# A change to a kernel

A Trainium2 kernel in raw Bass. Each change is traced through the code before it is run; then its result is given, and at the end why.

## The inputs

From the reference program:

~~~python
D_MODEL = 1024
BATCH = 1
SEQ = 512
DEPTH = 1
GRID_W = 64
CTX_LEN = 256
N_Q_HEADS = 8
N_KV_HEADS = 2
HEAD_DIM = 64
GROUP = N_Q_HEADS // N_KV_HEADS
ATTN_DIM = N_Q_HEADS * HEAD_DIM
KV_DIM = N_KV_HEADS * HEAD_DIM
CONV_DIM = D_MODEL - ATTN_DIM
MIX_DIM = ATTN_DIM + CONV_DIM
CONV_K = 3
OFF_K = ATTN_DIM
OFF_V = OFF_K + KV_DIM
OFF_B = OFF_V + KV_DIM
OFF_C = OFF_B + CONV_DIM
OFF_U = OFF_C + CONV_DIM
MIX_IN_DIM = OFF_U + CONV_DIM
D_FF = 2816
N_MOD = 9
ROPE_THETA = 10000.0
Q_BLOCK = 128
ATTN_SCALE = HEAD_DIM ** -0.5
EPS = 1e-6
D_MIX = D_MODEL
RET_HEADS = 4
RET_WIDTH = D_MIX // 2
RET_DK = RET_WIDTH // RET_HEADS
RET_DV = RET_WIDTH // RET_HEADS
GLA_HEADS = 4
GLA_WIDTH = D_MIX - RET_WIDTH
GLA_DV = GLA_WIDTH // GLA_HEADS
GLA_DK = GLA_DV // 2
GLA_RANK = 16
GLA_GATE_NORM = 16.0
CHUNK = 64
ROPE_BASE = 10000.0
N_KEYS = 128
N_EXPERTS = N_KEYS * N_KEYS
PEER_HEADS = 8
PEER_TOPK = 16
PEER_DQ = 256
PEER_BLOCK = 128
N_MOD_2 = 6
IN_COLS = sum(IN_SIZES)
def setup_inputs(seed=0):
    out = dict(first_inputs(seed))
    for name, value in second_inputs(seed + 1).items():
        if name != "x":
            out[name + "_2"] = value
    return out
def setup_inputs(seed=0):
    import zlib
    import numpy as np
    out = dict(_drawn_inputs(seed))
    spreads = {}
    factors = {'norm_ffn1': 4.836,
     'q_norm': 8.0,
     'k_norm': 8.0,
     'attn_out_norm': 3.888,
     'conv_out_norm': 3.896,
     'norm_ffn2': 5.283,
     'norm1_w_2': 5.11,
     'norm2_w_2': 4.561,
     'gla_gk_bias_f_2': 7.121,
     'gla_gk_bias_b_2': 7.716,
     'norm_f_w_2': 2.837}
    for name, (base, spread) in spreads.items():
        noise = np.random.default_rng([zlib.crc32(name.encode()), seed]).standard_normal(out[name].shape)
        drawn = base * np.exp(spread * noise) if base else spread * noise
        out[name] = __import__('jax').numpy.asarray(drawn.astype(out[name].dtype))
    for name, factor in factors.items():
        out[name] = (out[name] * factor).astype(out[name].dtype)
    return out
~~~

## The kernel

This version passes the check below. Parts that the changes do not touch are left out, as marked.

~~~python
from contextlib import ExitStack
import concourse.bass as bass
import numpy as np
from concourse import mybir
F32 = mybir.dt.float32
F32R = mybir.dt.float32r
U32 = mybir.dt.uint32
I32 = mybir.dt.int32
ALU = mybir.AluOpType
ACT = mybir.ActivationFunctionType
AX_X = mybir.AxisListType.X
ds = bass.ds
P = 128
D = 1024
# ... lines 15 to 17 left out
TC = T + C
# ... lines 19 to 23 left out
TILE = KD * P
SLOT = 4096
# ... lines 26 to 28 left out
MOD_COLS = 4 * P
# ... lines 30 to 36 left out
RET_SCALE = 128 ** -0.5
GLA_SCALE = 64 ** -0.5
CHUNK = 64
NCH = T // CHUNK
# ... lines 41 to 47 stand in the diff
for _name, _n in (("tokens", 6), ("ffn1_in", 44), ("ffn1_out", 16), ("q", 4), ("k", 1), ("v", 1), ("gb", 4), ("vT", 1),
                  ("gc", 4), ("u", 4), ("rope_q", 4), ("rope_k", 1), ("kdup", 2), ("scores", 32),
                  ("mix_out", 8), ("ffn2_in", 22), ("ffn2_out", 8), ("tokens2", 2), ("rq", 4), ("rk", 4),
                  ("rv", 8), ("rg", 4), ("gq", 2), ("gk", 2), ("gv", 8), ("gg", 4), ("lr", 1),
                  ("rope_r", 8), ("decay", 4), ("ret", 24), ("gla0", 9), ("gla1", 9), ("w_out", 8),
                  ("peer_q", 16), ("keys", 2), ("peer_s", 8), ("xb", 4), ("xtok", 4), ("rows", 2)):
    UNIT[_name] = _at
# ... lines 55 to 72 left out
ROWS = {}
# ... lines 74 to 82 left out
CONST = {}
# ... lines 84 to 89 left out
N_CONST = _at
# ... lines 91 to 97 left out
def constants():
    t = np.zeros((P, N_CONST), np.float32)
    def put(name, value):
        at, n = CONST[name]
# ... lines 102 to 126 left out
    for name, dim, place in (("pairs", HD, (p % 64) // 2), ("halves", 128, p % 64)):
        n = dim // 4
        inv = (np.float32(10000.0) ** (-np.arange(n, dtype=np.float32) / n)).astype(np.float32)
        ang = np.concatenate([(tok // 64).astype(np.float32)[:, None] * inv,
                              (tok % 64).astype(np.float32)[:, None] * inv], 1).T
        rope += [np.cos(ang)[place], np.sin(ang)[place]]
    dist = np.arange(N_DIST)[None, :] - 384 - p[:, None]
    return {"const": t, "dist": dist.astype(np.float32), "rope": np.concatenate(rope, 1).astype(np.float32)}
def grouped(inputs):
    out = {}
    for name in ("w_ada", "w_mod_2"):
# ... lines 138 to 143 stand in the diff
            return ctx.enter_context(nc.sbuf_tensor(name, [parts, cols], dt))
        def sb_split(name, cols):
            at = -(-nc.sbuf_base // 32) * 32
            return sb(name, cols), nc.alloc_sbuf_tensor_at(name + "_parts", [P, cols], F32R, offset=at)
        def pb(name, shape):
            return ctx.enter_context(nc.psum_tensor(name, shape, F32))
        def sem(name):
            return ctx.enter_context(nc.semaphore(name))
        acc = pb("acc", [P, 4, 512])
# ... lines 153 to 155 left out
        cst = sb("cst", N_CONST)
        resid = sb("resid", KD * TC)
        hid, hid_parts = sb_split("hid", 2 * KD * TC)
        wring, wring_parts = sb_split("wring", 2 * SLOT)
        modw = sb("modw", 2 * TILE)
        arena, arena_parts = sb_split("arena", 17148)
# ... lines 162 to 166 left out
        squares = sb("squares", 2 * TC)
        rstd = sb("rstd", TC)
        tmp = sb("tmp", TC)
# ... lines 170 to 174 left out
        modrows = sb("modrows", MOD_COLS)
        def c_(name, parts=P):
            at, n = CONST[name]
            return cst[0:parts, at:at + n]
        def v_(name, j=0, n=1):
            at = ROWS[name][0] + j
            return vec[:, at:at + n]
        ident, ones = c_("ident"), c_("ones")
# ... lines 183 to 205 left out
        def hi(at, *shape):
            n = int(np.prod(shape))
            v = hid[:, at:at + n]
            if len(shape) == 2:
                return v.rearrange("p (a b) -> p a b", a=shape[0])
            if len(shape) == 3:
                return v.rearrange("p (a b c) -> p a b c", a=shape[0], b=shape[1])
            return v
# ... lines 214 to 228 left out
        gq = modw[:, 0:2 * T].rearrange("p (a t) -> p a t", a=2)
        lr = modw[0:32, 2 * T:2 * T + TC]
        dist, cos_halves, sin_halves = hi(0, N_DIST), hi(1152, T), hi(1664, T)
        DX, DC = hi(3072, 2, N_DX), hi(4864, 2, N_DC)
        la = hi(6144, 2 * 2, TC).rearrange("p (d a) t -> p d a t", d=2)
        retP = hi(9216, 2, T)
        gG, gE, gkt, gS = ar(6144, 2, TC), ar(7680, 2, TC), ar(9216, 2, T), ar(10240, 2, NCH, P)
        gla_decay = dec[:, 48:64].rearrange("p (a c) -> p a c", a=2)
# ... lines 237 to 260 stand in the diff
        tok_loaded, tok2_loaded = sem("tok_loaded"), sem("tok2_loaded")
        const_loaded, vec_loaded = sem("const_loaded"), sem("vec_loaded")
        dist_loaded, keys_loaded = sem("dist_loaded"), sem("keys_loaded")
        w_loaded = [sem(f"w_loaded{i}") for i in range(W_RING)]
        w_high, w_ready = sem("w_high"), sem("w_ready")
        f_loaded = [sem(f"f_loaded{i}") for i in range(2)]
# ... lines 267 to 273 stand in the diff
        rows_zeroed, vec_turned, vec_ready, cond_ready = sem("rows_zeroed"), sem("vec_turned"), sem("vec_ready"), sem("cond_ready")
        sq_ready, sq_used, rstd_ready = sem("sq_ready"), sem("sq_used"), sem("rstd_ready")
        h_scaled, h_ready, x1_ready = sem("h_scaled"), sem("h_ready"), sem("x1_ready")
        silu_ready = sem("silu_ready")
        dve_step, act_step = sem("dve_step"), sem("act_step")
        normed = sem("normed")
        copied = sem("copied")
        negmax_ready, exp_ready, prob_ready = sem("negmax_ready"), sem("exp_ready"), sem("prob_ready")
        probT_ready, probT_act, probT_dve = sem("probT_ready"), sem("probT_act"), sem("probT_dve")
        o_ready, o_copied = sem("o_ready"), sem("o_copied")
        mods_ready, conv_ready = sem("mods_ready"), sem("conv_ready")
        pairs_loaded, halves_loaded = sem("pairs_loaded"), sem("halves_loaded")
        decay_abs, decay_exp, la_ready, ln_ready = sem("decay_abs"), sem("decay_exp"), sem("la_ready"), sem("ln_ready")
# ... lines 287 to 297 stand in the diff
        out_stored, inv_ready = sem("out_stored"), sem("inv_ready")
        block = ctx.enter_context(nc.Block())
        class Tally:
            def __init__(self):
                self.sq = self.job = self.step = 0
        def pairs(eng, steps, body, first=0):
            for s in range(first):
                body(s // 2, s % 2)
            if steps // 2 > first // 2:
# ... lines 307 to 311 left out
        def emptied(eng, u):
            eng.wait_ge(acc_free[u % 2], u // 2 + CREDIT)
        @block.tensor
        def _(pe):
# ... lines 316 to 381 left out
                nc.tensor.matmul(bank, c_("zero"), cst[:, 0:512], start=True, stop=True)
# ... lines 383 to 389 left out
            def ffn_in(name, width, halves, h_before, mods=False):
# ... lines 391 to 393 left out
                def step(i, blk):
                    for q in range(units):
                        sub, hf = q // halves, q % halves
                        u0 = base + q
                        b = 2 * (u0 % 2)
                        pe.wait_ge(acc_free[u0 % 2], i * halves + (u0 // 2 + 1))
                        for m in range(2):
# ... lines 401 to 403 left out
                            for k in range(KD):
                                if isinstance(i, int) and q == 0 and m == 0:
                                    pe.wait_ge(h_ready, h_before + k + 1)
                                at = slice(hf * width, (hf + 1) * width)
# ... lines 408 to 419 left out
            def ffn_out(name, width, halves, ff, uses, mods=False):
                base = UNIT[name]
                def step(i, p):
                    pe.wait_ge(f_loaded[p], i * 32 + (uses * 128 + 32))
                    for hf in range(halves):
                        u0 = base + p * halves + hf
                        b = 2 * (u0 % 2)
                        pe.wait_ge(acc_free[u0 % 2], i * halves + (u0 // 2 + 1))
                        for f in range(FT):
                            mm = product(acc[:, b, 0:width], Wf[:, p, f, :],
                                         ff[:, f, hf * width:(hf + 1) * width], f, FT - 1)
                        mm.then_inc(acc_ready, 1)
                    if mods:
                        mod_later(p, i + OUT_HALVES // 2, 1, i * 32 + 16 * (2 * FT + p + 1), stage=2 if isinstance(i, int) else 0)
# ... lines 434 to 565 left out
            for u in range(4):
                b = begin(UNIT["decay"] + u)
                at = (u // 2) * 256 + (u % 2) * P
# ... lines 569 to 596 left out
            for d in range(2):
# ... lines 598 to 608 left out
                for pr in range(2):
                    for hh in range(2):
                        h, at = 2 * pr + hh, pr * P + hh * 64
# ... lines 612 to 615 left out
                for pr in range(2):
                    b = begin(base + 3 + pr)
                    for c in range(NCH):
                        rows = slice(64 * (c % 2), 64 * (c % 2) + 64)
                        for hh in range(2):
                            h, at = 2 * pr + hh, pr * P + hh * 64
# ... lines 622 to 625 left out
                def gla_out(h):
                    emptied(pe, base + 5 + h)
                    for r in range(4):
                        nc.tensor.matmul(banks[h][:, r * P:(r + 1) * P], gv[:, r, h * P:(h + 1) * P],
                                         gP[:, h % 2, r * P:(r + 1) * P], start=(d == 0 and r == 0), stop=False,
                                         skip_group_check=True)
# ... lines 632 to 673 left out
            for t in range(4):
# ... lines 675 to 679 left out
                mm.then_inc(acc_ready, 1)
            for t in range(4):
                b = begin(UNIT["xtok"] + t)
                for j in range(KD):
                    mm = nc.tensor.transpose(acc[:, b + j // 4, (j % 4) * P:(j % 4 + 1) * P], x_[:, j, t * P:(t + 1) * P], ident)
                mm.then_inc(acc_ready, 1)
            pe.wait_ge(rowsrc_ready, 16)
            for w in range(2):
                b = begin(UNIT["rows"] + w)
                for j in range(KD):
                    mm = nc.tensor.matmul(acc[:, b + j // 4, (j % 4) * P:(j % 4 + 1) * P], rowsrc[:, (w * KD + j), :],
                                          ident, start=True, stop=True)
# ... lines 692 to 714 stand in the diff
            def link(ins):
                n.step += 1
                ins.then_inc(act_step, 1)
                act.wait_ge(act_step, n.step)
            def run(o, i, func, **kw):
                return nc.scalar.activation(o, i, func, **kw)
            def unit(u):
                act.wait_ge(acc_ready, u + 1)
                return 2 * (u % 2)
            def wide(b, cols=1024):
                return acc[:, b:b + 2, :].rearrange("p a n -> p (a n)")[:, 0:cols]
            def halves(o):
                return o.rearrange("p (a t) -> p a t", a=2)
            def stat(tiles, t, source, used=0, meanwhile=()):
                for j in range(tiles):
                    if n.sq >= 2:
                        act.wait_ge(sq_used, n.sq - 1)
                    run(sq[:, n.sq % 2, 0:t], source(j), ACT.Square).then_inc(sq_ready, 1)
# ... lines 733 to 764 left out
            def silus(name, width, halves, mods=False):
                base, s0, units = UNIT[name], TILE_OF[name], 2 * halves
                def step(i, w=None):
                    for q in range(units):
                        u0 = base + q
                        act.wait_ge(acc_ready, i * units + (u0 + 1))
                        run(sg[:, u0 % 2, 0:width], acc[:, 2 * (u0 % 2), 0:width], ACT.Silu).then_inc(silu_ready, 1)
                        if q % halves == halves - 1 and not (isinstance(i, int) and i == FT // 2 - 1):
                            for m in range(2):
                                high_part(s0 + W_RING + 2 * (q // halves) + m, i)
                        if mods:
                            group, source = i * 2 + (FIRST_GROUPS + (q + 1) // 2), w
                            if isinstance(i, int):
                                source = a["w_ada"] if group < ADA_GROUPS else a["w_mod_2"]
                            if source is a["w_mod_2"]:
                                group = group - ADA_GROUPS
                            mod_load(source, group, (q + 1) % 2, i * units + (FIRST_HALVES + q + 1))
# ... lines 782 to 795 left out
            at, rows = ROWS["conv_w"]
            act.dma_start(rows1[at:at + rows, :], a["conv_w"].rearrange("l k (j q) -> (l k j) q", q=P)).then_inc(vec_loaded, 16)
            for name in ("q_norm", "k_norm"):
                for hf in range(2):
                    at = ROWS[name][0]
# ... lines 801 to 835 left out
            def take(name, t, o, func=ACT.Copy, cols=T):
                u = UNIT[name] + t
                b = unit(u)
                src = acc[:, b, 0:T] if cols == T else acc[:, b:b + 2, 0:HALF]
                run(o, src, func).then_inc(acc_free[u % 2], 1)
# ... lines 841 to 869 left out
            for step in range(32 + 4):
# ... lines 871 to 885 left out
                if step >= 7 and (step - 7) % 4 == 0 or step == 35:
                    h = (step - 7) // 4
                    act.wait_ge(o_ready, h + 1)
                    rows = slice(64 * (h % 2), 64 * (h % 2) + 64)
                    run(mixT[rows, h // 2, :], misc[rows, :], ACT.Copy).then_inc(o_copied, 1)
            def heads(j):
                act.wait_ge(o_copied, 8)
                return mixT[:, j, :]
# ... lines 894 to 972 left out
            for h in range(4):
                def head(j, h=h):
                    act.wait_ge(o_copied, 9 + h)
                    return rq[:, h, :]
# ... lines 977 to 998 left out
            for h in range(4):
                act.wait_ge(gla_o, 4 + h + 1)
                run(og[:, h, :], banks[h], ACT.Copy).then_inc(o_copied, 1)
# ... lines 1002 to 1004 left out
            for h in range(4):
                def head(j, h=h):
                    act.wait_ge(o_copied, 13 + h)
                    return og[:, h, :]
                stat(1, T, head, 17 + h)
# ... lines 1010 to 1013 left out
            behind("w_out")
            shift(4, hi512r, lo512, ADA_TILES + 3 * KD, T, 3)
            for t in range(16):
# ... lines 1017 to 1028 stand in the diff
            for w, dst in enumerate((g2row, nfrow)):
# ... lines 1030 to 1060 stand in the diff
            n = Tally()
            V = nc.vector
            def link(ins):
                n.step += 1
                ins.then_inc(dve_step, 1)
                dve.wait_ge(dve_step, n.step)
            def unit(u):
                dve.wait_ge(acc_ready, u + 1)
                return 2 * (u % 2)
            def free(ins, u):
                ins.then_inc(acc_free[u % 2], 1)
            def wide(b, cols=1024):
                return acc[:, b:b + 2, :].rearrange("p a n -> p (a n)")[:, 0:cols]
# ... lines 1074 to 1078 left out
            def scale(norm, high, low, part, t, tile):
                kinds = ((0, 0, T), (1, T, TC))[:1 if t == T else 2]
                for j in range(KD + 1):
                    if j < KD:
                        for c, lo, up_to in kinds:
                            ins = V.scalar_tensor_tensor(low[:, j, lo:up_to], x_[:, j, lo:up_to], gain[:, norm, j, c:c + 1], rstd[:, lo:up_to],
                                                         ALU.mult, ALU.mult)
                        ins.then_inc(h_scaled, 1)
                    if j >= 1:
                        dve.wait_ge(h_high, 8 * norm + j)
                        for c, lo, up_to in kinds:
                            ins = V.scalar_tensor_tensor(part[:, j - 1, lo:up_to], low[:, j - 1, lo:up_to],
# ... lines 1091 to 1095 left out
            def modulation(stage, first, last, gain_of, half_of):
# ... lines 1097 to 1100 left out
                for norm, name, tile in gain_of:
                    ins = V.scalar_tensor_tensor(gain[:, norm], mod[:, tile:tile + KD, :], 1.0,
# ... lines 1103 to 1110 left out
            def swiglu(name, width, sides, done, mods=False):
                units, base = 2 * sides, UNIT[name]
                def step(i):
                    for q in range(units):
                        u0 = base + q
                        sub, hf = q // sides, q % sides
                        dve.wait_ge(silu_ready, i * units + (done + q + 1))
                        free(V.tensor_tensor(arena[:, ds(i * 2 * width * sides + (sub * sides + hf) * width, width)],
                                             sg[:, u0 % 2, 0:width], acc[:, 2 * (u0 % 2) + 1, 0:width], ALU.mult), u0)
                        if mods and q % 2 == 1:
                            mod_rows(misc[:, :], i * 2 + (FIRST_GROUPS + q // 2))
# ... lines 1122 to 1124 left out
            def residual(name, sides, ffn, mods=False):
                base = UNIT[name]
                def step(i, p):
                    for hf in range(sides):
                        u0 = base + p * sides + hf
                        dve.wait_ge(acc_ready, i * 2 * sides + (u0 + 1))
                        at, b = 0, 2 * (u0 % 2)
                        parts = [(0, 0, T)] if sides == 1 else [(0, 0, HALF)] if hf == 0 else [(0, HALF, T), (1, T, TC)]
                        for kind, lo, hi_ in parts:
                            x1 = resid[:, ds(i * 2 * TC + (p * TC + lo), hi_ - lo)]
                            ins = V.scalar_tensor_tensor(x1, acc[:, b, at:at + hi_ - lo],
                                                         halfg[:, ds(i * 4 + (16 * ffn + 2 * p + kind), 1)], x1,
                                                         ALU.mult, ALU.add)
                            at += hi_ - lo
                        free(ins, u0)
                    if mods and p == 1:
                        mod_rows(misc[:, :], i + OUT_HALVES // 2)
# ... lines 1142 to 1190 left out
            for t in range(5):
                width, dst = (T, qT[:, t, :]) if t < 4 else (TC, kT)
# ... lines 1193 to 1266 left out
            def take(name, t, o, src):
                u = UNIT[name] + t
                b = unit(u)
                free(V.tensor_copy(o, src(b)), u)
# ... lines 1271 to 1318 left out
            for d in range(2):
# ... lines 1320 to 1344 left out
                for pr in range(2):
                    if d == 0:
                        G4 = chunks(gG[:, pr, 0:T])
                        V.tensor_tensor(chunks(gE[:, pr, 0:T]), G4[:, :, CHUNK - 1:CHUNK].to_broadcast([P, NCH, CHUNK]), G4, ALU.subtract)
                        ins = V.tensor_tensor(gE[:, pr, T:TC], gG[:, pr, TC - 1:TC].to_broadcast([P, C]), gG[:, pr, T:TC], ALU.subtract)
                    else:
                        ins = V.tensor_tensor(gE[:, pr, :], gG[:, pr, :], la[:, d, pr, :], ALU.subtract)
# ... lines 1352 to 1361 left out
                for pr in range(2):
                    u = base + 3 + pr
                    b = unit(u)
                    for i in range(NCH - 1):
                        c = order[i]
                        ins = V.scalar_tensor_tensor(gS[:, pr, order[i + 1], :], gS[:, pr, c, :], gla_decay[:, pr, c:c + 1],
# ... lines 1368 to 1390 left out
            scale(4, hi512r, lo512, lo512r, T, ADA_TILES + 3 * KD)
            for t in range(1, 16, 2):
                take("peer_q", t, pq[:, t, :], lambda b: acc[:, b, :])
            for g in range(2):
                take("keys", g, kTr[:, 8 * g:8 * g + 8, :], lambda b: wide(b).rearrange("p (j n) -> p j n", j=8))
            for g in range(2):
                emptied(dve, UNIT["keys"] + g)
            for w in range(2):
# ... lines 1399 to 1498 stand in the diff
            def low_part(s, turn=0):
                pool.wait_ge(w_high, turn * W_RING + (s + 1))
                p, cols = s % W_RING, 32 if s == TILE_OF["w_out"] - 1 else P
                nc.gpsimd.tensor_tensor(Wlor[:, p, :, 0:cols], Wlo[:, p, :, 0:cols], Whir[:, p, :, 0:cols],
                                        ALU.subtract).then_inc(w_ready, 1)
            rounds = (TILE_OF["w_out"] - 1) // W_RING
            with pool.Fori(0, rounds) as turn:
                for s in range(W_RING):
# ... lines 1507 to 1534 stand in the diff
            def features(w):
                return w.rearrange("(k p) n -> p k n", p=P)
            def tile_load(s, w, col, cols=P, free=None):
                if free is None:
                    free = TILE_FREE[s]
                if not isinstance(free, int) or free > 0:
                    sp.wait_ge(acc_ready, free)
                sp.dma_start(Wlo[:, s % W_RING, :, 0:cols], features(w)[:, :, ds(col, cols)]).then_inc(w_loaded[s % W_RING], 16)
# ... lines 1543 to 1548 left out
                def step(i):
                    for f in range(2):
                        for m in range(2):
                            s = s0 + 2 * f + m
                            free = TILE_FREE[s] if isinstance(i, int) else i * 2 * halves + (UNIT[name] + (f - 1) * halves)
                            tile_load(s, w, i * 256 + (f * P + m * FF), free=free)
# ... lines 1555 to 1558 left out
                def step(i, p):
                    it = i * 2 + p
                    if isinstance(i, int):
                        sp.wait_ge(acc_ready, UNIT[name])
                    else:
                        sp.wait_ge(acc_ready, it * units + (UNIT[name] - units))
                    for m in range(2):
                        f = slice(11 * m, 11 * m + 11)
                        sp.dma_start(Wf[:, p, f, :], w.rearrange("(f p) n -> p f n", p=P)[:, f, ds(it * P, P)]).then_inc(f_loaded[p], 16)
# ... lines 1568 to 1572 left out
            for name in ("c", "c_ctx", "norm_ffn1", "norm_mix", "attn_out_norm", "conv_out_norm", "norm_ffn2",
                         "final_norm", "c_2", "c_ctx_2", "norm1_w_2", "norm2_w_2", "norm_f_w_2",
                         "gla_gk_bias_f_2", "gla_gk_bias_b_2"):
                at, rows = ROWS[name]
# ... lines 1577 to 1583 left out
            sp.wait_ge(acc_ready, UNIT["rope_q"])
            sp.dma_start(hid[:, 0:2 * T], a["rope"][:, 0:2 * T]).then_inc(pairs_loaded, 16)
            stage_load("mix_out", a["w_mix_out"][0])
            sp.wait_ge(acc_ready, UNIT["ffn2_in"])
            for r in range(2):
                sp.dma_start(tok2[:, r, :], a["ctx_2"][0][r * P:(r + 1) * P, :]).then_inc(tok2_loaded, 16)
# ... lines 1590 to 1592 left out
            sp.wait_ge(acc_ready, UNIT["rope_r"])
            sp.dma_start(hid[:, 1152:1152 + 2 * T], a["rope"][:, 2 * T:4 * T]).then_inc(halves_loaded, 16)
            sp.dma_start(dist, a["dist"]).then_inc(dist_loaded, 16)
            stage_load("w_out", a["w_out_2"][0])
            sp.wait_ge(acc_ready, UNIT["w_out"] + 1)
            for m, name in enumerate(("peer_k1_2", "peer_k2_2")):
                sp.dma_start(knat.rearrange("p (h m) n -> p h m n", m=2)[:, :, m, :],
                             a[name][0].rearrange("h n d -> n h d")).then_inc(keys_loaded, 16)
# ... lines 1601 to 1614 stand in the diff
    out = nc.dram_tensor("out", (1, T, D), F32, kind="ExternalOutput").ap()
    build(nc, aps, out)
    result = run_bass_kernel_spmd(nc, [arrays], core_ids=[0])
    return result.results[0]["out"]
~~~

## The check

Each version is built for the chip and then run in the instruction-level simulator with its race detector on. The run must end, and the outputs must be finite and agree with the reference within bounds. A version can fail by a data race, a semaphore race, a deadlock, NaN or inf, wrong values, a read of memory that it has not written, or a refusal by the build. The simulator fills memory that was never written with NaN and refuses most reads of bytes that still belong to an earlier tile.

## Change 1, to the kernel above

~~~diff
--- before.py
+++ after.py
@@ -41,7 +41,10 @@
 GATE_NORM = 16.0
 PEER_H, PEER_K, N_KEYS = 8, 16, 128
 SLOTS = PEER_H * PEER_K
-RING = 8
+N_HEADS = 4 * PEER_H
+N_PICKS = N_HEADS * PEER_K
+BATCH = 4
+SEARCH_PARTS = 14
 CREDIT = 2
 UNIT = {}
 _at = 0
@@ -138,6 +141,8 @@
         w = np.asarray(inputs[name])
         out[name] = w.reshape(KD, P, -1, MOD_COLS).transpose(2, 1, 0, 3).reshape(-1, P, KD * MOD_COLS)
     return out
+def expert_rows(inputs):
+    return np.concatenate([np.asarray(inputs["peer_down_2"])[0], np.asarray(inputs["peer_up_2"])[0]], 1)
 def build(nc, a, out):
     with ExitStack() as ctx:
         def sb(name, cols, dt=F32, parts=P):
@@ -237,24 +242,27 @@
         gkd, gkd_tok, gqz, gP = hi(0, 2, TC), hi(1536, 6, 256), hi(3072, 4, T), hi(5120, 2, T)
         og = hi(10240, 4, T)
         pq, s_all, xb = ar(0, 16, T), ar(8192, 4, 2048), ar(0, 4, D)
-        down = wring[:, :].rearrange("p (s n) -> p s n", s=RING)
-        up = [arena[:, 4096 + D * i:4096 + D * (i + 1)] for i in range(4)] + [hid[:, 6144 + D * i:6144 + D * (i + 1)] for i in range(4)]
+        pair = ([wring[:, 2 * D * i:2 * D * (i + 1)] for i in range(4)] + [arena[:, 4096 + 2 * D * i:4096 + 2 * D * (i + 1)] for i in range(2)]
+                + [modw[:, 0:2 * D]] + [hid[:, 4096 + 2 * D * i:4096 + 2 * D * (i + 1)] for i in range(3)]
+                + [resid[:, 2 * D * i:2 * D * (i + 1)] for i in range(1, 3)])
+        N_PAIRS, PAIRS_BEFORE_ROWS = len(pair), 7
         knat, kTr = hi(4096, 16, P), modw[:, 0:2048].rearrange("p (a n) -> p a n", a=16)
         xtok = hi(0, 4, D)
-        diag, rowsrc = hi(4096, 16, P), hi(4096, 16, P)
+        rowsrc = hi(4096, 16, P)
+        diag = ([squares[:, 1024 + P * i:1024 + P * (i + 1)] for i in range(4)] + [modrows[:, P * i:P * (i + 1)] for i in range(4)]
+                + [tmp[:, P * i:P * (i + 1)] for i in range(4)])
+        N_DIAG = len(diag)
         g2row, nfrow = resid[:, 0:D], resid[:, D:2 * D]
-        junk, fin = resid[:, 2 * D:3 * D], resid[:, 3 * D:4 * D]
         idx_all = squares[:, 0:512].bitcast(U32)
         g_all = squares[:, 512:1024]
         def pm(at, n):
             return hid[:, 10240 + at:10240 + at + n]
-        s_cur, s_less = pm(0, 256), pm(256, 256)
+        s_less = pm(256, 256)
         onehot = pm(512, 512)
         key_top, key_at = pm(1024, 32), pm(1056, 32).bitcast(U32)
         key_no, chosen = pm(1088, 32), pm(1120, 32)
         cand_at, cand_half = pm(1152, 16).bitcast(U32), pm(1168, 32).bitcast(U32)
         cand_no = pm(1200, 32)
-        stage = [pm(1232 + 16 * i, 16).bitcast(U32) for i in range(2)]
         p_top, p_exp, p_dot, p_act, p_w = (pm(1264 + 16 * i, 16) for i in range(5))
         p_neg, p_sum, p_inv, p_ssq, p_std, p_rstd = (pm(1344 + i, 1) for i in range(6))
         cand, cand_less = pm(1360, 256), pm(1616, 256)
@@ -267,7 +275,6 @@
         h_high, y_high, y_ready = sem("h_high"), sem("y_high"), sem("y_ready")
         mod_loaded = sem("mod_loaded")
         first_loaded = [sem(f"first_loaded{i}") for i in range(FIRST_HALVES)]
-        pool_go = sem("pool_go")
         mod_half_done, modrows_ready, mod_turned = sem("mod_half_done"), sem("modrows_ready"), sem("mod_turned")
         acc_ready = sem("acc_ready")
         acc_free = [sem(f"acc_free{i}") for i in range(2)]
@@ -287,11 +294,10 @@
         dist_arg, dist_exp, dist_done = sem("dist_arg"), sem("dist_exp"), sem("dist_done")
         gla_arg, gla_exp, gla_kd, gla_qk = sem("gla_arg"), sem("gla_exp"), sem("gla_kd"), sem("gla_qk")
         gla_states, gla_o = sem("gla_states"), sem("gla_o")
-        rowsrc_ready, tile_read, tile_done = sem("rowsrc_ready"), sem("tile_read"), sem("tile_done")
-        down_loaded = [sem(f"down_loaded{i}") for i in range(RING)]
-        up_loaded = [sem(f"up_loaded{i}") for i in range(RING)]
-        idx_ready, stage_ready = sem("idx_ready"), sem("stage_ready")
-        top_ready, p_exp_ready, topk_step, dve_go = sem("top_ready"), sem("p_exp_ready"), sem("topk_step"), sem("dve_go")
+        rowsrc_ready, tile_read = sem("rowsrc_ready"), sem("tile_read")
+        pair_loaded = [sem(f"pair_loaded{i}") for i in range(N_PAIRS)]
+        idx_ready = sem("idx_ready")
+        top_ready, p_exp_ready, topk_step = sem("top_ready"), sem("p_exp_ready"), sem("topk_step")
         dots_done, gelu_ready, weights_ready = sem("dots_done"), sem("gelu_ready"), sem("weights_ready")
         diag_ready, up_used = sem("diag_ready"), sem("up_used")
         ssq_ready, fstd_ready, fin_ready = sem("ssq_ready"), sem("fstd_ready"), sem("fin_ready")
@@ -692,23 +698,17 @@
                 mm.then_inc(acc_ready, 1)
             emptied(pe, UNIT["rows"])
             emptied(pe, UNIT["rows"] + 1)
-            for t in range(4):
-                b = 2 * (t % 2)
+            def weighted(n):
+                b, at = 2 * (n // SLOTS % 2), n % SLOTS
+                pe.wait_ge(diag_ready, n + 1)
+                for hf in range(2):
+                    mm = nc.tensor.matmul(acc[:, b + hf, :], diag[n % N_DIAG], pair[n % N_PAIRS][:, D + hf * 512:D + (hf + 1) * 512],
+                                          start=(at == 0), stop=(at == SLOTS - 1))
+                mm.then_inc(up_used, 1)
+            for t in range(4):
                 pe.wait_ge(tile_read, t + 1)
-                for hf in range(2):
-                    nc.tensor.matmul(acc[:, b + hf, :], c_("zero"), cst[:, 0:512], start=True, stop=False, skip_group_check=True)
-                with pe.Fori(0, PEER_H) as h:
-                    i = h + t * PEER_H
-                    for k in range(PEER_K):
-                        pe.wait_ge(diag_ready, i * PEER_K + (k + 1))
-                        pe.wait_ge(up_loaded[k % RING], i * 32 + (16 * (k // RING) + 16))
-                        for hf in range(2):
-                            mm = nc.tensor.matmul(acc[:, b + hf, :], diag[:, k, :], up[k % RING][:, hf * 512:(hf + 1) * 512],
-                                                  start=False, stop=False, skip_group_check=True)
-                        mm.then_inc(up_used, 1)
-                for hf in range(2):
-                    mm = nc.tensor.matmul(acc[:, b + hf, :], c_("zero"), cst[:, 0:512], start=False, stop=True, skip_group_check=True)
-                mm.then_inc(tile_done, 1)
+                for n in range(t * SLOTS, (t + 1) * SLOTS):
+                    weighted(n)
         @block.scalar
         def _(act):
             n = Tally()
@@ -1017,12 +1017,12 @@
                 if t % 2 == 0:
                     take("peer_q", t, pq[:, t, :])
                 ahead(TILE_OF["peer_q"] + t)
-            for u0 in range(0, 8, 2):
+            for u0 in range(8):
                 u = UNIT["peer_s"] + u0
                 b = unit(u)
-                run(s_all[:, u0 // 2, 0:1024], wide(b), ACT.Copy).then_inc(acc_free[u % 2], 1)
+                run(s_all[:, u0 // 2, 1024 * (u0 % 2):1024 * (u0 % 2) + 1024], wide(b), ACT.Copy).then_inc(acc_free[u % 2], 1)
             for name, dst in (("xb", xb), ("xtok", xtok)):
-                for t in range(0, 4, 2):
+                for t in range(4):
                     u = UNIT[name] + t
                     b = unit(u)
                     run(dst[:, t, :], wide(b), ACT.Copy).then_inc(acc_free[u % 2], 1)
@@ -1030,31 +1030,32 @@
                 u = UNIT["rows"] + w
                 b = unit(u)
                 run(dst, wide(b), ACT.Copy).then_inc(acc_free[u % 2], 1)
-            def softmax_exp(count):
-                act.wait_ge(top_ready, count)
+            def softmax_exp(i):
+                act.wait_ge(top_ready, i + 1)
                 run(p_exp, p_top, ACT.Exp, bias=p_neg, accum_out=p_sum).then_inc(p_exp_ready, 1)
-            def expert_weights(i):
-                act.wait_ge(dots_done, (i + 1) * PEER_K + RING)
-                run(p_act, p_dot, ACT.Gelu).then_inc(gelu_ready, 1)
-                act.wait_ge(weights_ready, i + 1)
-                for k in range(PEER_K):
-                    act.wait_ge(up_used, i * PEER_K + (k + 1))
-                    run(diag[:, k, :], ident, ACT.Copy, scale=p_w[:, k:k + 1]).then_inc(diag_ready, 1)
-            def expert_heads(first, last):
-                with act.Fori(first, last) as i:
-                    softmax_exp(i + 2)
-                    expert_weights(i)
+            def expert_weights(i, b):
+                part = slice(b * BATCH, (b + 1) * BATCH)
+                first = i * PEER_K + b * BATCH
+                act.wait_ge(dots_done, first + BATCH)
+                run(p_act[:, part], p_dot[:, part], ACT.Gelu).then_inc(gelu_ready, 1)
+                act.wait_ge(weights_ready, first // BATCH + 1)
+                for n in range(first, first + BATCH):
+                    if n >= N_DIAG:
+                        act.wait_ge(up_used, n - N_DIAG + 1)
+                    run(diag[n % N_DIAG], ident, ACT.Copy, scale=p_w[:, n % PEER_K:n % PEER_K + 1]).then_inc(diag_ready, 1)
             def final_std(t):
                 act.wait_ge(ssq_ready, t + 1)
                 run(p_std, p_ssq, ACT.Sqrt, scale=1.0 / D, bias=c_("eps")).then_inc(fstd_ready, 1)
+            softmax_exp(0)
             softmax_exp(1)
-            for t in range(4):
-                first = t * PEER_H
-                expert_heads(first, first + 1)
-                if t:
-                    final_std(t - 1)
-                expert_heads(first + 1, first + PEER_H - (t == 3))
-            expert_weights(4 * PEER_H - 1)
+            for i in range(N_HEADS):
+                for b in range(3):
+                    expert_weights(i, b)
+                if i + 2 < N_HEADS:
+                    softmax_exp(i + 2)
+                expert_weights(i, 3)
+                if i % PEER_H == 1 and i > PEER_H:
+                    final_std(i // PEER_H - 1)
             final_std(3)
         @block.vector
         def _(dve):
@@ -1399,100 +1400,183 @@
                 for j in range(KD):
                     col = mod[:, ADA_TILES + 5 * KD + j, 0:1] if w == 0 else v_("norm_f_w_2", j)
                     V.tensor_scalar(rowsrc[:, w * KD + j, :], ones, col, None, ALU.mult).then_inc(rowsrc_ready, 1)
-            for u0 in range(1, 8, 2):
-                take("peer_s", u0, s_all[:, u0 // 2, 1024:2048], wide)
-            TOPK_STEPS = 14
-            def topk(i):
-                done = [0]
-                def step(ins):
-                    done[0] += 1
-                    ins.then_inc(topk_step, 1)
-                    dve.wait_ge(topk_step, i * TOPK_STEPS + done[0])
-                    dve.sem_inc(dve_go, 1)
-                side = [slice(0, P), slice(P, 2 * P)]
-                step(V.tensor_copy(s_cur, arena[:, ds(i * 256 + 8192, 256)]))
+            def tops(i, part):
+                dve.wait_ge(topk_step, i * SEARCH_PARTS + part)
+            def side(i, m):
+                at = i % PEER_H * 256 + m * P
+                return s_all[:, i // PEER_H, at:at + P]
+            def side_less(m):
+                return s_less[:, m * P:(m + 1) * P]
+            def best_keys(i):
                 for m in range(2):
-                    ins = V.max(key_top[:, 16 * m:16 * m + 8], s_cur[:, side[m]])
-                step(ins)
+                    ins = V.max(key_top[:, 16 * m:16 * m + 8], side(i, m))
+                ins.then_inc(topk_step, 1)
+            def without_best_keys(i):
+                tops(i, 1)
                 for m in range(2):
-                    V.max_index(key_at[:, 16 * m:16 * m + 8], key_top[:, 16 * m:16 * m + 8], s_cur[:, side[m]])
-                    ins = V.match_replace(s_less[:, side[m]], key_top[:, 16 * m:16 * m + 8], s_cur[:, side[m]], -3e38)
-                step(ins)
+                    V.max_index(key_at[:, 16 * m:16 * m + 8], key_top[:, 16 * m:16 * m + 8], side(i, m))
+                    ins = V.match_replace(side_less(m), key_top[:, 16 * m:16 * m + 8], side(i, m), -3e38)
+                ins.then_inc(topk_step, 1)
+            def next_keys(i):
+                tops(i, 2)
                 for m in range(2):
-                    ins = V.max(key_top[:, 16 * m + 8:16 * m + 16], s_less[:, side[m]])
-                step(ins)
+                    ins = V.max(key_top[:, 16 * m + 8:16 * m + 16], side_less(m))
+                ins.then_inc(topk_step, 1)
+            def candidates(i):
+                tops(i, 3)
                 for m in range(2):
-                    V.max_index(key_at[:, 16 * m + 8:16 * m + 16], key_top[:, 16 * m + 8:16 * m + 16], s_less[:, side[m]])
-                step(V.tensor_tensor(cand.rearrange("p (a b) -> p a b", a=16), key_top[:, 0:16].unsqueeze(2).to_broadcast([P, 16, 16]),
-                                     key_top[:, 16:32].unsqueeze(1).to_broadcast([P, 16, 16]), ALU.add))
+                    V.max_index(key_at[:, 16 * m + 8:16 * m + 16], key_top[:, 16 * m + 8:16 * m + 16], side_less(m))
+                V.tensor_tensor(cand.rearrange("p (a b) -> p a b", a=16), key_top[:, 0:16].unsqueeze(2).to_broadcast([P, 16, 16]),
+                                key_top[:, 16:32].unsqueeze(1).to_broadcast([P, 16, 16]), ALU.add).then_inc(topk_step, 1)
+            def best_pairs(i):
+                tops(i, 4)
                 V.tensor_copy(key_no, key_at)
-                step(V.max(p_top[:, 0:8], cand))
+                V.max(p_top[:, 0:8], cand).then_inc(topk_step, 1)
+            def without_best_pairs(i):
+                tops(i, 5)
                 V.max_index(cand_at[:, 0:8], p_top[:, 0:8], cand)
-                step(V.match_replace(cand_less, p_top[:, 0:8], cand, -3e38))
-                step(V.max(p_top[:, 8:16], cand_less))
-                V.tensor_scalar(p_neg, p_top[:, 0:1], -1.0, None, ALU.mult).then_inc(top_ready, 1)
-                step(V.max_index(cand_at[:, 8:16], p_top[:, 8:16], cand_less))
+                V.match_replace(cand_less, p_top[:, 0:8], cand, -3e38).then_inc(topk_step, 1)
+            def next_pairs(i):
+                tops(i, 6)
+                V.tensor_scalar(p_neg, p_top[:, 0:1], -1.0, None, ALU.mult)
+                V.max(p_top[:, 8:16], cand_less).then_inc(top_ready, 1)
+                dve.sem_inc(topk_step, 1)
+            def places(i):
+                dve.wait_ge(top_ready, i + 1)
+                V.max_index(cand_at[:, 8:16], p_top[:, 8:16], cand_less).then_inc(topk_step, 1)
+            def halves_of_places(i):
+                tops(i, 8)
                 V.tensor_scalar(cand_half[:, 0:16], cand_at, 4, None, ALU.logical_shift_right)
-                step(V.tensor_scalar(cand_half[:, 16:32], cand_at, 15, None, ALU.bitwise_and))
-                step(V.tensor_copy(cand_no, cand_half))
-                pick = onehot.rearrange("p (k j) -> p k j", k=32)
-                step(V.tensor_tensor(pick, cand_no.unsqueeze(2).to_broadcast([P, 32, 16]),
-                                     c_("iota16").unsqueeze(1).to_broadcast([P, 32, 16]), ALU.is_equal))
+                V.tensor_scalar(cand_half[:, 16:32], cand_at, 15, None, ALU.bitwise_and).then_inc(topk_step, 1)
+            def numbers_of_places(i):
+                tops(i, 9)
+                V.tensor_copy(cand_no, cand_half).then_inc(topk_step, 1)
+            pick = onehot.rearrange("p (k j) -> p k j", k=32)
+            def one_hots(i):
+                tops(i, 10)
+                V.tensor_tensor(pick, cand_no.unsqueeze(2).to_broadcast([P, 32, 16]),
+                                c_("iota16").unsqueeze(1).to_broadcast([P, 32, 16]), ALU.is_equal).then_inc(topk_step, 1)
+            def picked_keys(i):
+                tops(i, 11)
                 for m in range(2):
                     half = pick[:, 16 * m:16 * m + 16, :]
                     ins = V.tensor_tensor(half, half, key_no[:, 16 * m:16 * m + 16].unsqueeze(1).to_broadcast([P, 16, 16]), ALU.mult)
-                step(ins)
-                step(V.tensor_reduce(chosen, pick, AX_X, ALU.add))
-                V.scalar_tensor_tensor(idx_all[:, ds(i * PEER_K, PEER_K)], chosen[:, 0:16], float(N_KEYS), chosen[:, 16:32],
+                ins.then_inc(topk_step, 1)
+            def key_numbers(i):
+                tops(i, 12)
+                V.tensor_reduce(chosen, pick, AX_X, ALU.add).then_inc(topk_step, 1)
+            def expert_numbers(i):
+                tops(i, 13)
+                V.scalar_tensor_tensor(idx_all[:, i * PEER_K:(i + 1) * PEER_K], chosen[:, 0:16], float(N_KEYS), chosen[:, 16:32],
                                        ALU.mult, ALU.add).then_inc(idx_ready, 1)
-                assert done[0] == TOPK_STEPS
+                dve.sem_inc(topk_step, 1)
             def softmax(i):
                 dve.wait_ge(p_exp_ready, i + 1)
-                dve.sem_inc(dve_go, 1)
                 V.reciprocal(p_inv, p_sum).then_inc(inv_ready, 1)
                 dve.wait_ge(inv_ready, i + 1)
-                V.tensor_scalar(g_all[:, ds(i * PEER_K, PEER_K)], p_exp, p_inv, None, ALU.mult)
-            def dots(t, i):
-                for s in range(PEER_K):
-                    dve.wait_ge(down_loaded[s % RING], i * 32 + 16 * (s // RING + 1))
-                    V.scalar_tensor_tensor(down[:, s % RING, :], down[:, s % RING, :], 1.0, xb[:, t, :], ALU.mult, ALU.mult,
-                                           accum_out=p_dot[:, s:s + 1]).then_inc(dots_done, 1)
-            def weights(i):
-                dve.wait_ge(gelu_ready, i + 1)
-                V.tensor_tensor(p_w, p_act, g_all[:, ds(i * PEER_K, PEER_K)], ALU.mult).then_inc(weights_ready, 1)
+                V.tensor_scalar(g_all[:, i * PEER_K:(i + 1) * PEER_K], p_exp, p_inv, None, ALU.mult)
+            def first_search(i):
+                best_keys(i)
+                without_best_keys(i)
+                next_keys(i)
+                candidates(i)
+                best_pairs(i)
+                without_best_pairs(i)
+                next_pairs(i)
+                places(i)
+                halves_of_places(i)
+                numbers_of_places(i)
+                one_hots(i)
+                picked_keys(i)
+                key_numbers(i)
+                expert_numbers(i)
+            def dot(i, s):
+                n = i * PEER_K + s
+                rows = pair[n % N_PAIRS][:, 0:D]
+                dve.wait_ge(pair_loaded[n % N_PAIRS], 16 * (n // N_PAIRS + 1))
+                V.scalar_tensor_tensor(rows, rows, 1.0, xb[:, i // PEER_H, :], ALU.mult, ALU.mult,
+                                       accum_out=p_dot[:, s:s + 1]).then_inc(dots_done, 1)
+            def weights(i, b):
+                part = slice(b * BATCH, (b + 1) * BATCH)
+                dve.wait_ge(gelu_ready, i * (PEER_K // BATCH) + b + 1)
+                V.tensor_tensor(p_w[:, part], p_act[:, part], g_all[:, i * PEER_K + b * BATCH:i * PEER_K + (b + 1) * BATCH],
+                                ALU.mult).then_inc(weights_ready, 1)
             def finish(t):
-                dve.wait_ge(tile_done, t + 1)
-                if t:
-                    dve.wait_ge(out_stored, t * 16)
-                V.tensor_tensor(fin, acc[:, 2 * (t % 2):2 * (t % 2) + 2, :].rearrange("p a n -> p (a n)"), g2row,
+                sum_, res = xb[:, t, :], xtok[:, t, :]
+                dve.wait_ge(up_used, (t + 1) * SLOTS)
+                V.tensor_tensor(sum_, acc[:, 2 * (t % 2):2 * (t % 2) + 2, :].rearrange("p a n -> p (a n)"), g2row,
                                 ALU.mult).then_inc(tile_read, 1)
                 dve.wait_ge(tile_read, CREDIT + t + 1)
-                link(V.tensor_tensor(fin, fin, xtok[:, t, :], ALU.add))
-                V.scalar_tensor_tensor(junk, fin, 1.0, fin, ALU.mult, ALU.mult, accum_out=p_ssq).then_inc(ssq_ready, 1)
+                link(V.tensor_tensor(res, res, sum_, ALU.add))
+                V.scalar_tensor_tensor(sum_, res, 1.0, res, ALU.mult, ALU.mult, accum_out=p_ssq).then_inc(ssq_ready, 1)
                 dve.wait_ge(fstd_ready, t + 1)
                 link(V.reciprocal(p_rstd, p_std))
-                V.scalar_tensor_tensor(fin, fin, p_rstd, nfrow, ALU.mult, ALU.mult).then_inc(fin_ready, 1)
-            def heads(t, first, last):
-                with dve.Fori(t * PEER_H + first, t * PEER_H + last) as i:
-                    topk(i + 1)
-                    dots(t, i)
-                    softmax(i + 1)
-                    weights(i)
+                V.scalar_tensor_tensor(res, res, p_rstd, nfrow, ALU.mult, ALU.mult).then_inc(fin_ready, 1)
+            def head(i):
+                j = i + 2
+                more = j < N_HEADS
+                dot(i, 0)
+                if more:
+                    best_keys(j)
+                dot(i, 1)
+                if more:
+                    without_best_keys(j)
+                dot(i, 2)
+                if more:
+                    next_keys(j)
+                dot(i, 3)
+                if more:
+                    candidates(j)
+                weights(i, 0)
+                dot(i, 4)
+                if more:
+                    best_pairs(j)
+                dot(i, 5)
+                if more:
+                    without_best_pairs(j)
+                dot(i, 6)
+                if more:
+                    next_pairs(j)
+                dot(i, 7)
+                if more:
+                    places(j)
+                weights(i, 1)
+                dot(i, 8)
+                if more:
+                    halves_of_places(j)
+                dot(i, 9)
+                if more:
+                    numbers_of_places(j)
+                dot(i, 10)
+                if more:
+                    one_hots(j)
+                dot(i, 11)
+                if more:
+                    picked_keys(j)
+                weights(i, 2)
+                dot(i, 12)
+                if more:
+                    key_numbers(j)
+                dot(i, 13)
+                if more:
+                    expert_numbers(j)
+                dot(i, 14)
+                if more:
+                    softmax(j)
+                dot(i, 15)
+                weights(i, 3)
             emptied(dve, UNIT["peer_s"])
-            topk(0)
-            for name, dst in (("xb", xb), ("xtok", xtok)):
-                for t in range(1, 4, 2):
-                    take(name, t, dst[:, t, :], wide)
+            emptied(dve, UNIT["peer_s"] + 1)
+            first_search(0)
+            softmax(0)
+            first_search(1)
+            softmax(1)
             for w in range(2):
                 emptied(dve, UNIT["rows"] + w)
-            softmax(0)
-            for t in range(4):
-                heads(t, 0, 1)
-                if t:
-                    finish(t - 1)
-                heads(t, 1, PEER_H - (t == 3))
-            dots(3, 4 * PEER_H - 1)
-            weights(4 * PEER_H - 1)
+            for i in range(N_HEADS):
+                head(i)
+                if i % PEER_H == 1 and i > PEER_H:
+                    finish(i // PEER_H - 1)
             finish(3)
         @block.gpsimd
         def _(pool):
@@ -1507,28 +1591,20 @@
                     low_part(s, turn)
             for s in range(rounds * W_RING, N_TILES):
                 low_part(s)
-            pool.sem_inc(dots_done, RING)
-            pool.sem_inc(up_used, PEER_K)
-            with pool.Fori(0, 2 * PEER_H) as pair:
-                for p in range(2):
-                    i = pair * 2 + p
-                    pool.wait_ge(idx_ready, i + 1)
-                    pool.sem_inc(pool_go, 1)
-                    nc.gpsimd.tensor_copy(stage[p], idx_all[:, ds(i * PEER_K, PEER_K)]).then_inc(stage_ready, 1)
-                    pool.wait_ge(stage_ready, i + 1)
-                    pool.sem_inc(pool_go, 1)
-                    for s in range(PEER_K):
-                        pool.wait_ge(dots_done, i * PEER_K + (s + 1))
-                        pool.sem_inc(pool_go, 1)
-                        nc.gpsimd.indirect_dma_start(down[:, s % RING, :], None, a["peer_down_2"][0],
-                                                     bass.IndirectOffsetOnAxis(ap=stage[p][:, s:s + 1], axis=0)
-                                                     ).then_inc(down_loaded[s % RING], 16)
-                    for s in range(PEER_K):
-                        pool.wait_ge(up_used, i * PEER_K + (s + RING + 1))
-                        pool.sem_inc(pool_go, 1)
-                        nc.gpsimd.indirect_dma_start(up[s % RING], None, a["peer_up_2"][0],
-                                                     bass.IndirectOffsetOnAxis(ap=stage[p][:, s:s + 1], axis=0)
-                                                     ).then_inc(up_loaded[s % RING], 16)
+            def gather(n):
+                if n % PEER_K == 0:
+                    pool.wait_ge(idx_ready, n // PEER_K + 1)
+                if n >= N_PAIRS:
+                    pool.wait_ge(up_used, n - N_PAIRS + 1)
+                nc.gpsimd.indirect_dma_start(pair[n % N_PAIRS], None, a["peer_rows"],
+                                             bass.IndirectOffsetOnAxis(ap=idx_all[:, n:n + 1], axis=0)
+                                             ).then_inc(pair_loaded[n % N_PAIRS], 16)
+            for n in range(N_PICKS):
+                if n == 4:
+                    pool.wait_ge(acc_ready, UNIT["peer_s"] + 8)
+                if n == PAIRS_BEFORE_ROWS:
+                    pool.wait_ge(acc_ready, UNIT["rows"] + 2)
+                gather(n)
         @block.sync
         def _(sp):
             sp.sem_inc(tile_read, CREDIT)
@@ -1601,14 +1677,16 @@
             stage_load("peer_q", a["peer_w_q_2"][0])
             for t in range(4):
                 sp.wait_ge(fin_ready, t + 1)
-                sp.dma_start(out[0][t * P:(t + 1) * P, :], fin).then_inc(out_stored, 16)
+                sp.dma_start(out[0][t * P:(t + 1) * P, :], xtok[:, t, :]).then_inc(out_stored, 16)
             sp.wait_ge(out_stored, 4 * 16)
 def kernel(**inputs):
     import concourse.bacc as bacc
     from concourse.bass_utils import run_bass_kernel_spmd
     nc = bacc.Bacc("TRN2", target_bir_lowering=False, num_devices=1)
     arrays, aps = {}, {}
-    for name, value in {**inputs, **constants(), **grouped(inputs)}.items():
+    for name, value in {**inputs, **constants(), **grouped(inputs), "peer_rows": expert_rows(inputs)}.items():
+        if name in ("peer_down_2", "peer_up_2"):
+            continue
         value = np.ascontiguousarray(value)
         arrays[f"in_{name}"] = value
         aps[name] = nc.dram_tensor(f"in_{name}", value.shape, mybir.dt.from_np(value.dtype), kind="ExternalInput").ap()
~~~

### Trace

1. Hunks in order.
- Constants: `RING` goes; `N_HEADS` = 32, `N_PICKS` = 512, `BATCH` = 4 and `SEARCH_PARTS` = 14 arrive.
- `expert_rows` joins down and up rows into [16384, 2048].
- Buffers: 12 `pair` slots of 2048 columns in wring, arena, modw, hid and resid; 12 `diag` slots in squares, modrows and tmp; stage, fin, junk and s_cur go.
- Semaphores: `pair_loaded[12]` replaces the two rings; pool_go, dve_go, stage_ready and tile_done go.
- PE: unrolled `weighted(n)`, with real start/stop flags.
- ACT: takes every peer_s, xb and xtok unit; gelu and diag run in batches of four.
- DVE: the search is split into 14 parts placed between dots; `finish` works in xb and xtok.
- Pool: `gather(n)` directly from idx_all.
- SP stores xtok; the host drops the two expert tables.

2. Bounds. T = 512, C = 256 and TC = 768 follow from the inputs and shapes. wring has 8192 columns, exactly 4 pairs. modw has 2048, exactly one. hid has 12288; its pairs cover 4096..10240, below `pm` at 10240 and above xtok at 0..4096. resid has 6144; its pairs cover 2048..6144, above g2row and nfrow. The arena pairs cover 4096..8192, between xb (0..4096) and s_all (8192..16384). squares has 1536 columns: idx_all, g_all, then four diags ending at 1536. modrows has 512 and tmp 768; four diags need 512. No live buffers overlap and no allocation grows.

3. Can an early gather overwrite bytes still in use? n = 0..3 go to wring after `idx_ready` 1. That needs s_all, hence peer_s, hence every peer_q matmul that read wring. n = 4, 5 hit pq and n = 6 hits kTr, all read by peer_s; `pool.wait_ge(acc_ready, UNIT["peer_s"] + 8)` covers all eight units. n = 7 hits rowsrc and n = 10, 11 hit x_ in resid; `UNIT["rows"] + 2` comes after the xtok transposes and row matmuls, and the Trainium skill's TensorE page states that matmuls complete in program order. These lines close it.

4. Slot reuse. gather(12) waits `up_used` 1, and gather(511) waits 500. PE raises up_used for n only after `diag_ready` n+1. That diag follows `dots_done`, which follows the dot that waited `pair_loaded` at 16*(n//12+1). So PE's missing load wait is covered transitively, and the dot's in-place write to columns 0..1023 is also finished. Each slot has its own semaphore and one transfer in flight, so the DMA page's warning about mixed completions on a shared semaphore does not bite. The last value is 16*43 = 688 for slots 0 to 7.

5. Is s_all complete when searched? `emptied` for unit u waits u//2 + 2, while `begin`-style waits use u//2 + 1, so it means unit u itself was freed. Heads 0 and 1 read the first 512 columns of tile 0, inside peer_s unit 0, and DVE waits on units 0 and 1. Heads 2 and up follow the waits on both rows units, and ACT copied everything earlier. `i % PEER_H * 256 + m * P` in tile i//8 equals the old flat i*256. Each parity's acc_free increments stay ordered, because unit u+2 starts only after u is freed.

6. topk_step counts for search i, relative to 14i: best_keys 1, without_best_keys 2, next_keys 3, candidates 4, best_pairs 5, without_best_pairs 6, next_pairs 7 by `dve.sem_inc`, places 8, halves 9, numbers 10, one_hots 11, picked 12, key_numbers 13, expert_numbers 14 by `dve.sem_inc`. The waits 1..6 and 8..13 match.
Does a sem_inc fire before its engine instruction completes? The PSUM page warns that a sequencer increment is no completion signal. Nothing takes 7 or 14 as one: `places` waits `top_ready`, attached to V.max, and idx_all is guarded by `idx_ready`, attached to the writing instruction. Value 8 needs places itself, since 6 was already waited and the sem_inc is issued before it. Value 15 needs the second V.max of the next search. Closed.

7. Same-engine read-after-write is not safe on DVE without a wait, says the VectorE page. key_top, s_less, cand, cand_less, cand_at, cand_half, cand_no, onehot and chosen each have a `tops` or top_ready wait between writer and reader. key_no is copied at part 5 and read at part 12. p_inv has `inv_ready`. g_all of head j is written in head j-2 and read after gelu_ready waits that depend on later dots. Heads 0 and 1 are covered the same way.

8. Shared small buffers. p_top and p_neg of search j are rewritten only after softmax(j-1) waited p_exp_ready. p_exp and p_sum are rewritten after top_ready j+1, raised behind softmax(j-1) on DVE. p_dot parts are rewritten after gelu_ready; p_act after weights_ready. p_w part b of head i+1 is written after a gelu that sits behind head i's diags in ACT's FIFO. Closed.

9. Deadlock. For head 0: dots 0..3 fill dots_done to 4, ACT gelus, DVE's weights(0,0) waits gelu_ready 1, ACT makes diags 0..3, PE runs them. ACT then reaches softmax_exp(2) after batch 2; its top_ready 3 comes from next_pairs(2) after dot 6, so it is already issued. DVE's softmax(2) after dot 14 waits for that exp, which does not need batch 3. dot(0,12) needs gather 12, needing pick 0, in a batch already weighted. At head 30, `more` is false and ACT's `i + 2 < N_HEADS` is false as well. Search j's indices finish in head j-2, ahead of their gathers. No cycle.

10. Tiles and PSUM. Tile t uses banks 2*(t%2) and the next one. PE's tile 2 waits tile_read 3, which finish(0) gives after head 9, before head 16. Tile 3 waits 4, given by finish(1) after head 17, before head 24. finish(t) waits up_used (t+1)*128; the final increment belongs to the second half's matmul, after the first half. `start=(at == 0)` is per bank, and each group owns its bank, so the clearing stays correct. ACT calls final_std at the same i = 9, 17, 25 and at the end.

11. finish writes xb tile t after all its dots, and xtok tile t is never gathered over. sum_ is covered by the `tile_read` CREDIT + t + 1 wait, res by link. The SP store waits fin_ready, and no later tile rewrites that xtok slice.

12. Operands and values. Offsets are a U32 column of idx_all, like the former staging column; the DMA page names indirect DMA from GpSimd as its use. down is columns 0..1023 and up 1024..2047, matching `dot` and `weighted`. The diag matmul remains F32 on 128 partitions.
First diag writes reuse squares, modrows and tmp. Their last earlier uses are partly in lines left out; the printed chain through acc_ready and dots_done places the earlier PE and DVE phases before them.

13. No fault was found. The riskiest access is the gather into live regions at n = 4..11, closed by the two acc_ready waits; next is the sequencer increment of topk_step, closed by top_ready and idx_ready. The forecast is a pass, with remaining doubt over unseen uses of tmp and modrows.

Verdict before the run: it passes the check (chance of passing: 82 in 100).

### Result

The version passed the check. It also gave the right result on a Trainium2 chip.

## Why change 1 passed

A near version deadlocked:

~~~text
DeadlockException: Deadlock detected!
simulate(): machine quiescent with 55 timeline(s) still parked — deadlock:
  core 0 I-12250: parked on SemWait { wait: SyncWait { sync_type: semaphore, id: 174, ant_name: Some("tile_done"), wait_mode: sem_ge_imm, wait_value: Some(1), wait_reg: None }, receive_overhead_ns: 7 }
  core 0 I-14841: parked on SemWait { wait: SyncWait { sync_type: semaphore, id: 195, ant_name: Some("up_used"), wait_mode: sem_ge_imm, wait_value: Some(161), wait_reg: None }, receive_overhead_ns: 8 }
[cut]
~~~

From that version to this one:

~~~diff
--- before.py
+++ after.py
@@ -295,5 +295,5 @@
         gla_arg, gla_exp, gla_kd, gla_qk = sem("gla_arg"), sem("gla_exp"), sem("gla_kd"), sem("gla_qk")
         gla_states, gla_o = sem("gla_states"), sem("gla_o")
-        rowsrc_ready, tile_read, tile_done = sem("rowsrc_ready"), sem("tile_read"), sem("tile_done")
+        rowsrc_ready, tile_read = sem("rowsrc_ready"), sem("tile_read")
         pair_loaded = [sem(f"pair_loaded{i}") for i in range(N_PAIRS)]
         idx_ready = sem("idx_ready")
@@ -1504,5 +1504,5 @@
             def finish(t):
                 sum_, res = xb[:, t, :], xtok[:, t, :]
-                dve.wait_ge(tile_done, t + 1)
+                dve.wait_ge(up_used, (t + 1) * SLOTS)
                 V.tensor_tensor(sum_, acc[:, 2 * (t % 2):2 * (t % 2) + 2, :].rearrange("p a n -> p (a n)"), g2row,
                                 ALU.mult).then_inc(tile_read, 1)
~~~

The easiest place to break was the handover from PE to `finish(t)`. The old PE block ended each tile with `mm.then_inc(tile_done, 1)`; `weighted(n)` raises only `up_used`. The passing `finish` therefore waits `dve.wait_ge(up_used, (t + 1) * SLOTS)`. The 128th increment of a tile sits on its last matmul, second half, and matmuls complete in program order (the Trainium skill's TensorE page).

The near version kept `dve.wait_ge(tile_done, t + 1)`, a semaphore that no printed line raises. I-12250 is parked on `tile_done` >= 1, which is `finish(0)`, called after head 9. By then DVE has issued dots 0 to 159, so `up_used` can reach 160 and no more. I-14841, parked on `up_used` >= 161, is very likely `gather(172)`, since 172 - 12 + 1 = 161. A diag waiting for 161 would also be n = 172, but ACT cannot reach it without `dots_done` 176 (`first + BATCH` for the batch that starts at 172).

The deciding rule comes from the code: a wait needs an increment that reaches its value. The message confirms it. In the passing version 128 is reached well before 160, so DVE goes on. The chip run shows the same for the passing version; the near version on a chip is not run.

The trace in hindsight. Step 10 decided it: it ties `finish(t)` to `up_used` at (t+1)*128 and to the second half's matmul. Step 9's "No cycle" holds, though it does not name the dropped `tile_done` producer. Steps 3, 5 and 12 lean on left-out PE lines, the unprinted `begin` and earlier uses of `tmp` and `modrows`. The doubt in step 13 over those two buffers is settled for this version by the simulator pass, and the chip run gave the right result.

To carry over. When a rewrite drops the instruction that raised a semaphore, list every wait on that semaphore and check that each now counts something the new loop raises, to a value the new loop reaches.
